# A change to a kernel

A Trainium2 kernel in Tile. Each change is traced through the code before it is run; then its result is given, and at the end why.

## The inputs

From the reference program:

~~~python
D_MODEL = 1024
BATCH = 1
SEQ = 512
DEPTH = 2
N_MIXERS = 2
HEAD_DIM = 64
N_MIX_HEADS = 12
N_MEM_HEADS = 4
MEM_LEN = 256
D_MIX = N_MIX_HEADS * HEAD_DIM
D_MEM = N_MEM_HEADS * HEAD_DIM
D_CAT = D_MIX + D_MEM
D_FF = -(-8 * D_MODEL // (3 * 256)) * 256
N_REL_BUCKETS = 32
REL_MAX_EXACT = 16
REL_MAX_DIST = 2048
Q_BLOCK = 128
NSA_KV_HEADS = 2
NSA_GROUP = N_MIX_HEADS // NSA_KV_HEADS
CMP_LEN = 32
CMP_STRIDE = 16
CMP_HIDDEN = 256
SEL_BLOCK = 64
N_SEL = 16
WINDOW = 512
N_BRANCH = 3
FORCE_BONUS = 1e4
NSA_IN = D_MIX + 6 * NSA_KV_HEADS * HEAD_DIM + N_MIX_HEADS * N_BRANCH + D_MEM
Q_LORA = 256
KV_LORA = 128
IDX_HEADS = 8
IDX_DIM = 64
DSA_TOPK = 256
DSA_IN = Q_LORA + KV_LORA + IDX_DIM + IDX_HEADS + D_MEM
N_NSA_LAYERS = (DEPTH + 1) // 2
N_DSA_LAYERS = DEPTH // 2
NEG = -1e30
EPS = 1e-6
kernel_name = 'hybrid_nsa_dsa_memory_trunk'
~~~

The reference program's inputs, by name, type and shape:

~~~text
x: float32 [1, 512, 1024]
mem: float32 [1, 256, 1024]
rel_bias: float32 [32, 12]
norm_mix: float32 [2, 1024]
norm_ffn: float32 [2, 1024]
norm_mem: float32 [2, 1024]
w_mem_kv: float32 [2, 1024, 512]
w_out: float32 [2, 1024, 1024]
ffn_gate: float32 [2, 1024, 2816]
ffn_up: float32 [2, 1024, 2816]
ffn_down: float32 [2, 2816, 1024]
nsa_w_in: float32 [1, 1024, 1828]
nsa_gate_b: float32 [1, 36]
nsa_cmp_pos_k: float32 [1, 32, 64]
nsa_cmp_pos_v: float32 [1, 32, 64]
nsa_cmp_k_w1: float32 [1, 2048, 256]
nsa_cmp_k_b1: float32 [1, 256]
nsa_cmp_k_w2: float32 [1, 256, 64]
nsa_cmp_k_b2: float32 [1, 64]
nsa_cmp_v_w1: float32 [1, 2048, 256]
nsa_cmp_v_b1: float32 [1, 256]
nsa_cmp_v_w2: float32 [1, 256, 64]
nsa_cmp_v_b2: float32 [1, 64]
dsa_w_in: float32 [1, 1024, 712]
dsa_q_norm: float32 [1, 256]
dsa_kv_norm: float32 [1, 128]
dsa_w_q_up: float32 [1, 256, 768]
dsa_w_uk: float32 [1, 128, 12, 64]
dsa_w_uv: float32 [1, 128, 12, 64]
dsa_w_q_idx: float32 [1, 256, 512]
dsa_kidx_norm: float32 [1, 64]
norm_final: float32 [1024]
~~~

## The kernel

This version passes the check below. Parts that the changes do not touch are left out, as marked.

~~~python
import math
from contextlib import ExitStack
import concourse.bass as bass
import concourse.tile as tile
from concourse import mybir
from concourse._compat import with_exitstack
F32 = mybir.dt.float32
F32R = mybir.dt.float32r
AF = mybir.ActivationFunctionType
OP = mybir.AluOpType
AX = mybir.AxisListType
PSUM = bass.MemoryType.PSUM
T, D, NT, KD = 512, 1024, 4, 8
H, DH, NMEM, MEML = 12, 64, 4, 256
DFF = 2816
NEG = -1e30
EPS = 1e-6
NB, MAXD, EXACT = 32, 2048, 16
RW = 640
SW = 512
CW = 912
NCMP, CL, CS, CHID = 31, 32, 16, 256
# ... lines 23 to 29 stand in the diff
PTM = 100000
SBE = 2
PTE = 2
TKO = (1,2,3)
SB0 = 4
SB1 = 3
PT0 = 3
PT1 = 2
OT = 2
BANKS = dict(s=2, t=3, o=2, f=1)
# ... lines 40 to 43 left out
PP0 = ("s","t","oo","fot","st")
PH0 = ("s","t","o","f","st")
PF = ("sst","","","t","t","o","f")
LAG = 3
# ... lines 48 to 54 left out
PT = ("st","t","","fst","o")
# ... lines 56 to 59 left out
PRE_ = (0,0,0,1)
# ... lines 61 to 84 left out
def _pool(tc, **k):
    return tc.tile_pool(**({} if 'space' in k else dict(reuse_waits='tile')), **k)
@with_exitstack
def tile_trunk(ctx: ExitStack, tc: tile.TileContext, A, out):
    nc = tc.nc
    dve, act, pool, pe, dma = nc.vector, nc.scalar, nc.gpsimd, nc.tensor, nc.sync.dma_start
    const = ctx.enter_context(_pool(tc, name="const", bufs=1))
    big = ctx.enter_context(_pool(tc, name="big", bufs=1))
    dram = ctx.enter_context(_pool(tc, name="dram", bufs=1, space=bass.MemoryType.DRAM))
    uid = [0]
    WP = {}
    def weights(wb, rb=2, over=False):
# ... lines 97 to 102 left out
        WP.update(es=es, w=wb, r=rb, p=es.enter_context(tc.tile_pool(name=nm("wp"), bufs=1, side="right", reuse_waits="tile")))
    HS = {}
    def hslots(fp, order):
        HS.update(fp=fp, order=order, n=0)
    def hslot(dt=F32R):
        tag = HS["order"][HS["n"] % len(HS["order"])]
        HS["n"] += 1
        where = HS["fp"] if tag == "hx" else WP["h"]
        return where.tile([128, 1024], dt, name=nm("hh"), tag=tag, bufs=2)
    class Two:
        def __init__(self, a, b):
            self.t = a, b
        def __getitem__(self, at):
            p, k, n = at
            if isinstance(k, slice):
                return self.t[k.start // 4][p, 0:k.stop - k.start, n]
            return self.t[k // 4][p, k % 4, n]
    class Lent:
        def __init__(self, own, lent):
            self.own, self.lent = own, lent
        def tile(self, shape, dt, name=None, tag=None, bufs=1):
            if tag in self.lent:
                where, tag, bufs = self.lent[tag]
                return where.tile(shape, dt, name=name, tag=tag, bufs=bufs)
            return self.own.tile(shape, dt, name=name, tag=tag, bufs=bufs)
    def nm(s):
        uid[0] += 1
        return f"{s}_{uid[0]}"
    def f(ap):
        return ap.bitcast(F32)
    def small(shape, tag, bufs=4):
        return const.tile(shape, F32, name=nm(tag), tag=tag, bufs=bufs)
    ident = const.tile([128, 128], F32, name="ident")
    pool.iota(ident, pattern=[[1, 128]], base=0, channel_multiplier=-1, allow_small_or_imprecise_dtypes=True)
    dve.tensor_scalar(ident, ident, 0.0, None, op0=OP.is_equal)
# ... lines 138 to 145 left out
    def bank(role):
        tags = PS[role]
        PS[role] = tags[1:] + tags[:1]
        return psum.tile([128, 512], F32, name=nm(role), tag=tags[0], bufs=BANKS[tags[0]])
    def phase(s, t, o, f, x, X="", Z=""):
        PS.update(s=s, t=t, o=o, f=f, x=x, X=X, Z=Z)
    def bcast_rows(src, n, dst):
        dma(dst, bass.AP(tensor=src.tensor, offset=src.offset, ap=[[0, dst.shape[0]], [1, n]]))
    def gain(src, where, bufs=1):
        g = where.tile([128, D], F32, name=nm("g"), tag="g", bufs=bufs)
        bcast_rows(src, D, g)
        return g
    def row_rstd(src, scr):
        ss = small([128, 1], "ss")
        act.activation(scr, src, AF.Square, accum_out=ss)
        r = small([128, 1], "rstd")
        pool.tensor_scalar(r, ss, 1.0 / D, EPS, op0=OP.mult, op1=OP.add)
        pool.tensor_tensor(r, r, mhalf[:, 0:1], op=OP.pow)
        return r
    def norm_steps(g, np_, use, by_pool, use_half=None):
        part = {}
        def pre(t):
            sq = np_.tile([128, 512], F32, name=nm("sq"), tag="sq", bufs=1)
# ... lines 169 to 172 left out
        def after(t):
            xn = np_.tile([128, D], F32, name=nm("xn"), tag="xn", bufs=2)
            s1 = small([128, 1], "ss2")
# ... lines 176 to 193 left out
    def scale_row(src, r, g, dst, by_pool=(0, 0)):
        for j in range(2):
            scale_half(src, r, g, dst, j, by_pool[j])
    def split(src, hi, lo):
        act.copy(hi, src)
        dve.tensor_sub(lo, src, f(hi))
    def to_T(src, hi, lo, t):
        for k0 in (0, 4):
            p = bank("x")
            for k in range(4):
                pe.transpose(p[:, k * 128:(k + 1) * 128], src[:, (k0 + k) * 128:(k0 + k + 1) * 128], ident)
            q = slice(t * 128, (t + 1) * 128)
            split(p.rearrange("p (k q) -> p k q", k=4), hi[:, k0:k0 + 4, q], lo[:, k0:k0 + 4, q])
    def split_pool(src, hi, lo):
        pool.tensor_scalar(hi, src, 1.0, 0.0, op0=OP.mult, op1=OP.add)
        pool.tensor_sub(lo, src, f(hi))
    def split_ap(src, hi, lo):
        act.copy(hi, src)
        pool.tensor_sub(lo, src, f(hi))
    ENG = split, split_ap, split_pool
    def wpieces(rv, by_col, eng=split):
        a, b = rv.shape[1], rv.shape[2]
        out_ = []
        if by_col:
            cuts = [(slice(None), slice(c, min(b, c + 128))) for c in range(0, b, 128)]
        else:
            st = max(1, 1024 // b)
            cuts = [(slice(c, min(a, c + st)), slice(None)) for c in range(0, a, st)]
        for ca, cb in cuts:
            v = rv[:, ca, cb]
            m = v.shape[1] * v.shape[2]
            hi, lo = [WP["p"].tile([128, 1024], F32R, name=nm(x), tag=x, bufs=WP["w"])
                      for x in ("whi", "wlo")]
            h, l = [x[:, :m].rearrange("p (a b) -> p a b", b=v.shape[2]) for x in (hi, lo)]
            eng(v, h, l)
# ... lines 229 to 238 stand in the diff
        dma(rv, src)
        return wpieces(rv, by_col, eng)
    def mm3(o, ah, al, bh, bl, start, stop):
        pe.matmul(o, ah, bh, start=start, stop=False)
        pe.matmul(o, ah, bl, start=False, stop=False)
        pe.matmul(o, al, bh, start=False, stop=stop)
    def proj_T(xh, xl, nk, W, n, evac, N=512, tag="f", eng=split, where=None):
        step = min(512, 1024 // nk // 128 * 128)
        for c0 in range(0, n, step):
            cn = min(step, n - c0)
            ws = wsplit(W[:, c0:c0 + cn].rearrange("(k p) c -> p k c", p=128), True, where, eng=eng)
            for m, (wh, wl) in enumerate(ws):
                o = bank(tag)[:, :N]
                for k in range(nk):
                    mm3(o, wh[:, k], wl[:, k], xh[:, k, :N], xl[:, k, :N], k == 0, k == nk - 1)
                evac(c0 // 128 + m, o)
    def proj_tok(xh, xl, nk, load, n, evac, step, nt=NT, tag="f"):
        ks = []
        for k0 in range(0, nk, step):
            ks += [(wh[:, j, :], wl[:, j, :]) for wh, wl in load(k0, min(step, nk - k0)) for j in range(wh.shape[1])]
        for t in range(nt):
            s = slice(t * 128, (t + 1) * 128)
            o = bank(tag)[:, :n]
            for k, (wh, wl) in enumerate(ks):
                mm3(o, xh[:, k, s], xl[:, k, s], wh, wl, k == 0, k == nk - 1)
            evac(t, o)
    def rows(W, where=None, eng=split):
        return lambda k0, kn: wsplit(W[k0 * 128:(k0 + kn) * 128, :].rearrange("(k p) c -> p k c", p=128), False,
                                     where, eng=eng)
# ... lines 268 to 273 left out
    def dup_hl(p, hi, lo):
        for s in (slice(0, 64), slice(64, 128)):
            act.copy(hi[s], p)
            dve.tensor_sub(lo[s], p, f(hi[s]))
    scrd = dram.tile([H, RW], F32, name="relrow")
    skd = dram.tile([H, 128, SW], F32, name="relskew")
    def build_rows(rp):
        rb = rp.tile([NB, H], F32, name="rb")
        dma(rb, A["rel_bias"])
# ... lines 283 to 294 left out
        pool.iota(pc, pattern=[[0, 1]], base=0, channel_multiplier=1, allow_small_or_imprecise_dtypes=True)
        dve.tensor_scalar(bk, bk, pc, None, op0=OP.is_equal)
        p = bank("o")
        pe.matmul(p[:H], rb, bk, start=True, stop=True)
        row = rp.tile([H, RW], F32, name="row")
        dve.memset(row[:, T:], NEG)
        dve.tensor_copy(row[:, :T], p[:H])
        dma(scrd, row)
    def build_skew():
        a = scrd[:]
# ... lines 305 to 315 stand in the diff
        def ek(m, p):
            for s in range(2):
                dup_hl(p[s * 64:(s + 1) * 64], kmh[:, 2 * m + s, :], kml[:, 2 * m + s, :])
        proj_T(mt[0], mt[1], KD, W[:, 0:256], 256, ek, N=MEML, eng=ENG[MWK[i][0]], where=where)
        def ev(t, p):
            v = p.rearrange("p (h d) -> p h d", h=NMEM)
            if f32:
                act.copy(vm[:, t], v)
                return
            act.copy(vm[t][:, :, 0:64], v)
            dve.tensor_sub(vm[t][:, :, 64:128], v, f(vm[t][:, :, 0:64]))
        proj_tok(mt[0], mt[1], KD, rows(W[:, 256:512], where, ENG[MWK[i][1]]), 256, ev, 4, nt=2)
    def o_evac(o, odd, st, work, dsth, dstl, n, bufs=1):
        s = slice(64, 128) if odd else slice(0, 64)
        if not odd:
            st["tmp"] = work.tile([128, n], F32, name=nm("otmp"), tag="otmp", bufs=bufs)
            st["cf"] = work.tile([128, n], F32, name=nm("ocat"), tag="ocat", bufs=bufs)
        act.copy(st["tmp"][s], o[64:128, :n])
        dve.tensor_add(st["cf"][s], o[0:64, :n], st["tmp"][s])
        if odd:
            split(st["cf"], dsth, dstl)
    def pt_piece(work, blocks, bufs, by_pool=False, wide=4):
        p = bank("t")
        n = len(blocks)
        for j, b in enumerate(blocks):
            pe.transpose(p[:, j * 128:(j + 1) * 128], b, ident)
        w = 128 * (wide or n)
        hi = work.tile([128, w], F32R, name=nm("pth"), tag="pth", bufs=bufs)
        lo = work.tile([128, w], F32R, name=nm("ptl"), tag="ptl", bufs=bufs)
# ... lines 345 to 367 left out
    def mem_attend(qm, kv, work, dst, f32=False):
        kmh, kml, vm = kv
        for pr in range(2):
            for hp in range(2):
# ... lines 372 to 394 left out
                st = {}
# ... lines 396 to 417 left out
    def head_attend(nb, pr, q, kh, kl, v, M, fac, neg, identr, o, started, work, sbb, ptb, wide=4, rows_=None):
# ... lines 419 to 427 left out
        for j in range(2):
# ... lines 429 to 435 left out
            for brs, rh, rl in groups:
                p = bank("s")
                wd = n * len(brs)
                pv = p[:, :wd]
# ... lines 440 to 484 left out
    def out_units(stage, W, cat, mcat, res, eng=split_pool, pre=None, after=None, between=None, catA=None, where=None):
        def load(half):
            ws = []
            for k in stage[::2]:
                src = W[k * 128:(k + 2) * 128, half * 512:(half + 1) * 512]
                ws += wsplit(src.rearrange("(k p) c -> p k c", p=128), False, eng=eng)
            return [(wh[:, j, :], wl[:, j, :]) for wh, wl in ws for j in range(wh.shape[1])]
        def one(half, t, ks):
            s = slice(t * 128, (t + 1) * 128)
            cs = slice(half * 512, (half + 1) * 512)
            o = bank("f")
            for j, k in enumerate(stage):
                xh, xl = [(mcat[x][:, k - 6, s] if mcat and k >= 6 else
                           catA[x][:, k, s] if catA and k < 2 else cat[x][:, k, s]) for x in range(2)]
                mm3(o, xh, xl, ks[j][0], ks[j][1], j == 0, j == len(stage) - 1)
            if where:
                c = where.tile([128, 512], F32, name=nm("rad"), tag="rad", bufs=RAB)
                act.copy(c, o)
                pool.tensor_add(res[t][:, cs], c, res[t][:, cs])
            else:
                dve.tensor_add(res[t][:, cs], o, res[t][:, cs])
        if after is None:
            for half in range(2):
                ks = load(half)
                for t in range(NT):
                    one(half, t, ks)
                    yield
        else:
            both = [load(half) for half in range(2)]
            between()
            for t in range(NT):
                one(0, t, both[0])
                pre(t)
                one(1, t, both[1])
                after(t)
# ... lines 520 to 692 stand in the diff
        for _ in g:
            pass
    rs_slot = big.tile([128, NT, D], F32, name="res", tag="res")
    res = [rs_slot[:, t, :] for t in range(NT)]
    kvd = [dram.tile([128, n], F32, name=f"kv1{j}") for j, n in enumerate((1024, 1024, 512))]
    with ExitStack() as L0:
        weights(WB0)
        phase(*PP0)
        W0 = A["nsa_w_in"][0]
        lp = L0.enter_context(_pool(tc, name="l0", bufs=1))
# ... lines 703 to 707 left out
        gates = lp.tile([128, NT, 36], F32, name="gates")
        C = lp.tile([128, 3, NT, 4, 32], F32, name="C")
        pool.memset(C, NEG)
        xh = big.tile([128, KD, T], F32R, name="xh0", tag="xh")
        xl = big.tile([128, KD, T], F32R, name="xl0", tag="xl")
        def p_q(m):
            proj_T(xh, xl, KD, W0[:, m * 128:(m + 1) * 128], 128,
                   lambda _, p: stack_hl(p, 0.125, [qs[2 * m], qs[2 * m + 1]]), eng=ENG[PQE[m]])
        with ExitStack() as MA:
            mp = MA.enter_context(_pool(tc, name="ma", bufs=1))
            kv0 = [mp.tile([128, NMEM, MEML], F32R, name=n) for n in ("kmh", "kml")]
            kv0.append([mp.tile([128, NMEM, 128], F32R, name=f"vm{t}") for t in range(2)])
            with _pool(tc, name="st", bufs=1) as sp:
                xm, rs = [], []
# ... lines 722 to 726 left out
                    scr = sp.tile([128, D], F32, name=nm("xn"), tag="xn", bufs=2)
# ... lines 728 to 734 left out
                for t in range(NT):
                    xn = sp.tile([128, D], F32, name=nm("xn"), tag="xn", bufs=2)
# ... lines 737 to 753 left out
            def e_raw(m, p):
                for g in range(2):
                    for par in range(2):
                        src = p[g * 64:(g + 1) * 64, :].rearrange("p (u j a) -> p a j u", a=2, j=8)[:, par]
# ... lines 758 to 763 left out
            proj_T(xh, xl, KD, W0[:, 1572:1828], 256, lambda m, p: stack_hl(p, 0.125, qm[2 * m:2 * m + 2]),
                   eng=ENG[PRE_[1]])
# ... lines 766 to 875 left out
            def cbias(c):
                for h in range(4 * c, 4 * c + 4):
# ... lines 878 to 880 left out
                    for x in range(NT):
                        n = (T - 1 - 31 - 128 * x) // 16 + 1
                        src = bass.AP(tensor=a.tensor, offset=a.offset + 31 + 128 * x, ap=[a.ap[0], [16, n]])
# ... lines 884 to 892 left out
            drain(ma)
        lq = L0.enter_context(_pool(tc, name="lq", bufs=1))
        qs.update({h: lq.tile([128, T], F32R, name=f"qs{h}") for h in range(4, H)})
# ... lines 896 to 936 left out
        with _pool(tc, name="work0", bufs=1) as work:
            units = iter(())
            stages = ST0
            st = [{}, {}]
            for h in range(H):
                g = h // 6
                steps1(ORDH[h])
                if h == 4:
                    cat = [big.tile([128, KD, T], F32R, name=f"cat0{x}", tag=n) for x, n in enumerate(("xh", "xl"))]
                if h in stages:
                    drain(units)
                    units = out_units(stages[h], A["w_out"][0], cat, mcat, res, catA=catA)
                M = lp.tile([128, T], F32, name=nm("M"), tag="M", bufs=2)
                skew(M, h, T)
                for pr in range(2):
                    c = slice(pr * 256, (pr + 1) * 256)
                    o = bank("o")[:, :256]
# ... lines 954 to 963 left out
                    o_evac(o, h % 2, st[pr], work, *[(catA if h < 4 else cat)[x][:, h // 2, c] for x in range(2)], 256, OT)
                    next(units, None)
            drain(units)
    W1_ = A["dsa_w_in"][0]
    keep = ctx.enter_context(_pool(tc, name="keep", bufs=1))
    wi = keep.tile([128, NT, 8], F32, name="wi")
    sco = {1: keep.tile([128, 256], F32, name="sco1")}
    with ExitStack() as F:
        ng = F.enter_context(_pool(tc, name="npf0", bufs=1))
# ... lines 973 to 979 stand in the diff
            gu0.append(gu_load(0, fp, 0))
        X, to_X = x_halves(fp)
        phase(*PL0)
        drain(out_units(STL0, A["w_out"][0], cat, None, res, split,
                        *norm_steps(gain(A["norm_ffn"][0], np_), np_, to_X, NSP), before_ffn))
        phase(*PF)
# ... lines 986 to 992 stand in the diff
            b = big.tile([128, 4096], F32R, name="s1fl", tag="fl")
            cqh, cql = [b[:, j * 1024:(j + 1) * 1024].rearrange("p (a q) -> p a q", a=2) for j in range(2)]
            ckh, ckl, kih, kil = [b[:, 2048 + j * T:2048 + (j + 1) * T] for j in range(4)]
            LA["lat"] = cqh, cql, ckh, ckl, kih, kil
            cn2, gq, rl2 = [ip.tile([128, n], F32, name=f"in1{x}", tag=x) for n, x in ((1024, "a"), (1024, "b"), (512, "c"))]
            scr = gq[:, 512:768]
            bcast_rows(A["dsa_q_norm"][0], 256, gq[:, 0:256])
            bcast_rows(A["dsa_kv_norm"][0], 128, gq[:, 256:384])
            bcast_rows(A["dsa_kidx_norm"][0], 64, gq[:, 384:448])
            secs = [(0, 256), (256, 128), (384, 64)]
            def e_in(t, p):
                ss = small([128, 3], "ss3")
                for j, (a, n) in enumerate(secs):
                    act.activation(scr[:, :n], p[:, a:a + n], AF.Square, scale=float(n) ** -0.5, accum_out=ss[:, j:j + 1])
                r = small([128, 3], "rstd3")
                pool.tensor_scalar(r, ss, 1.0, EPS, op0=OP.mult, op1=OP.add)
                pool.tensor_tensor(r, r, mhalf[:, 0:3], op=OP.pow)
                cn = cn2[:, t % 2 * 512:(t % 2 + 1) * 512]
                for j, (a, n) in enumerate(secs):
                    k = 2 if j == 2 else 1
                    dve.scalar_tensor_tensor(cn[:, a:a + k * n].rearrange("p (k n) -> p k n", k=k),
                                             p[:, None, a:a + n].to_broadcast([128, k, n]), r[:, j:j + 1],
                                             gq[:, None, a:a + n].to_broadcast([128, k, n]), op0=OP.mult, op1=OP.mult)
                dve.tensor_scalar(wi[:, t, :], p[:, 448:456], 8.0 ** -0.5 * 64.0 ** -0.5, None, op0=OP.mult)
                p2 = bank("t")
                for j in (3, 0, 1, 2):
                    pe.transpose(p2[:, j * 128:(j + 1) * 128], cn[:, j * 128:(j + 1) * 128], ident)
                q = slice(t * 128, (t + 1) * 128)
                split(p2[:, 384:512], kih[:, q], kil[:, q])
                split(p2[:, 0:256].rearrange("p (a q) -> p a q", a=2), cqh[:, :, q], cql[:, :, q])
                split(p2[:, 256:384], ckh[:, q], ckl[:, q])
            hl_ = big.tile([128, 8, T], F32R, name="qi", tag="fh")
            qi = [hl_[:, h, :] for h in range(8)]
            LA["qi"] = qi
            def scores(i, by_pool, where=None):
                n = (i + 1) * 128
                for h in range(8):
                    o = bank("s")[:, :n]
# ... lines 1031 to 1033 left out
                    if where is None:
                        rl = rl2[:, h % 2 * 256:(h % 2 + 1) * 256]
                    else:
                        rl = where.tile([128, T], F32, name=nm("rl"), tag="rl", bufs=RL)
                    act.activation(rl[:, :n], o, AF.Relu)
                    w = wi[:, i, h:h + 1]
                    if by_pool:
                        d = sco[i] if h == 0 else rl[:, :n]
                        pool.tensor_scalar(d, rl[:, :n], w, 0.0, op0=OP.mult, op1=OP.add)
                        if h:
                            pool.tensor_add(sco[i], sco[i], rl[:, :n])
                    elif h == 0:
                        dve.tensor_scalar(sco[i], rl[:, :n], w, None, op0=OP.mult)
                    else:
                        dve.scalar_tensor_tensor(sco[i], rl[:, :n], w, sco[i], op0=OP.mult, op1=OP.add)
# ... lines 1049 to 1068 stand in the diff
                o = bank("f")[:, :456]
                for k, (wh, wl) in enumerate(ks):
                    mm3(o, xh[:, k, s], xl[:, k, s], wh, wl, k == 0, k == KD - 1)
                e_in(t, o)
                if t % 2:
                    q_half(t // 2)
                if t == 1:
                    scores(1, SP1)
            return each
# ... lines 1078 to 1091 stand in the diff
        phase(*PP1)
        lp = L1.enter_context(_pool(tc, name="l1", bufs=1))
        cqh, cql, ckh, ckl, kih, kil = LA["lat"]
        xh, xl = LA["x"]
        identr = lp.tile([128, 128], F32R, name="identr")
        dve.tensor_copy(identr, ident)
        neg = [None] + [lp.tile([128, (i + 1) * 128], F32R, name=f"neg{i}") for i in range(1, NT)]
        with ExitStack() as EARLY:
            ep = EARLY.enter_context(tc.tile_pool(name="early1", bufs=1, side="right", reuse_waits="tile"))
            qm = [ep.tile([128, T], F32R, name=f"qm1{h}") for h in range(NMEM)]
            sco.update({i: ep.tile([128, (i + 1) * 128], F32, name=f"sco{i}") for i in (2, 3)})
            IDX = ExitStack()
            ep = IDX.enter_context(tc.tile_pool(name="idx", bufs=1, side="right", reuse_waits="tile"))
            def topk(i):
                for r in range(TOPK // 8):
# ... lines 1107 to 1109 left out
                    if r % 4 == 3:
                        yield
                dve.tensor_scalar(neg[i], sco[i], -2e38, NEG, op0=OP.is_gt, op1=OP.mult)
            def values():
                wv = A["dsa_w_uv"][0].rearrange("r h d -> r (h d)")
                ws = wsplit(wv.rearrange("r (a c) -> r a c", a=2), False)
                vhl = [(h_[:, j, :], l_[:, j, :]) for h_, l_ in ws for j in range(h_.shape[1])]
                for t in range(NT):
                    q = slice(t * 128, (t + 1) * 128)
                    for a in range(2):
                        p = bank("f")[:, :384]
                        mm3(p, ckh[:, q], ckl[:, q], vhl[a][0], vhl[a][1], True, True)
                        pv = p.rearrange("p (h d) -> p h d", d=64)
# ... lines 1123 to 1142 left out
            cat = [big.tile([128, KD, T], F32R, name=f"cat1{x}", tag=n) for x, n in enumerate(("xh", "xl"))]
# ... lines 1144 to 1149 left out
            work = EARLY.enter_context(tc.tile_pool(name="mwork1", bufs=1, side="right", reuse_waits="tile"))
            heads = {}
            def prep(m):
# ... lines 1153 to 1166 left out
                raw = wraw(128)[:, :128]
                dma(raw, A["dsa_w_uk"][0].rearrange("r h d -> r (h d)")[:, m * 128:(m + 1) * 128])
                wd = raw.rearrange("p (s d) -> p s d", s=2)[:, :, None, :].to_broadcast([128, 2, 2, 64])
                wh = w.tile([128, 2, 2, 64], F32R, name=nm("ukh"), tag="ukh", bufs=1)
                wl = w.tile([128, 2, 2, 64], F32R, name=nm("ukl"), tag="ukl", bufs=1)
                split_pool(wd, wh, wl)
                for s in range(2):
# ... lines 1174 to 1176 left out
                    pv = p.rearrange("p (k b n) -> p k b n", b=1, n=128)
# ... lines 1178 to 1189 left out
            st = [None, None]
# ... lines 1191 to 1210 left out
            def early():
                for m in range(EH // 2):
                    prep(m)
                    yield
                    for h in (2 * m, 2 * m + 1):
                        part(h, 0, WE_, SBE, PTE, 1, 3)
                        yield
            def select():
                for i in TKO:
                    yield from topk(i)
            todo = dict(t=select(), v=values(), m=mem_attend(qm, kv1, work, [x[:, 6:8, :] for x in cat], True), h=early())
            if UNITS:
                todo["u"] = out_units((6, 7), A["w_out"][1], cat, None, res, where=work if RAB else None)
            for step in ORDL:
                next(todo[step], None)
            for step in "vmhtu":
                drain(todo.get(step, ()))
        phase(*PH1)
        units = iter(())
        stages = ST1
        with _pool(tc, name="work1", bufs=1) as work:
            for h in range(H):
                s = h % 2
                if s == 0 and max(h + 2, EH) < H and h + 2 >= EH:
                    prep(h // 2 + 1)
                if h in stages:
                    drain(units)
                    units = out_units(stages[h], A["w_out"][1], cat, None, res)
                for pr in range(1 if h < EH else 0, 2):
                    part(h, pr, work, SB1, PT1, OT)
                    next(units, None)
            drain(units)
        del WE_
    with ExitStack() as F:
# ... lines 1245 to 1251 stand in the diff
            gu0.append(gu_load(1, fp, 0))
        X, to_X = x_halves(fp)
        phase(*PL1)
        drain(out_units(STL1, A["w_out"][1], cat, None, res, split,
                        *norm_steps(gain(A["norm_ffn"][1], np_), np_, to_X, NSP), before_ffn))
        phase(*PF)
        gfin = gain(A["norm_final"], np_)
        def out_half(t, xn, j):
            c = slice(j * 512, (j + 1) * 512)
            dma(out[0, t * 128:(t + 1) * 128, c], xn[:, c])
        ffn(1, fp, gu0, X, res,
            lambda: norm_steps(gfin, np_, None, (0, 0), out_half))
    WP["es"].close()
_INS = ['x', 'mem', 'rel_bias', 'norm_mix', 'norm_ffn', 'norm_mem', 'w_mem_kv', 'w_out', 'ffn_gate', 'ffn_up',
        'ffn_down', 'nsa_w_in', 'nsa_gate_b', 'nsa_cmp_pos_k', 'nsa_cmp_pos_v', 'nsa_cmp_k_w1', 'nsa_cmp_k_b1',
# ... lines 1267 to 1286 left out
~~~

## The check

Each version is built for the chip and then run in the instruction-level simulator with its race detector on. The run must end, and the outputs must be finite and agree with the reference within bounds. A version can fail by a data race, a semaphore race, a deadlock, NaN or inf, wrong values, a read of memory that it has not written, or a refusal by the build. The simulator fills memory that was never written with NaN and refuses most reads of bytes that still belong to an earlier tile. Tile gives a tile its slot at its first write; tiles of one tag take their slots in the order in which the code first writes them, while other ready work may be reordered; a deadlock over slots is found when the kernel is built.

## Change 1, to the kernel above

~~~diff
--- before.py
+++ after.py
@@ -23,7 +23,9 @@
 TOPK = 128
 WB0 = 3
 WBH0 = 2
-WBF = 4
+WBF = 3
+CHUNK = (2, 5, 3, 4)
+RQ = 6
 WB1 = 2
 EH = 6
 WE = 6
@@ -229,10 +231,12 @@
             out_.append((h, l))
         return out_
     def wraw(n, where=None):
+        assert n <= 1024
         if where is not None:
-            return where.tile([128, 2048], F32, name=nm("rawb"), tag="rawb", bufs=2)
-        assert n <= 1024
+            return rq(where)
         return WP["p"].tile([128, 1024], F32, name=nm("raw"), tag="raw", bufs=WP["r"])
+    def rq(fp, dt=F32):
+        return fp.tile([128, 1024], dt, name=nm("rq"), tag="rq", bufs=RQ)
     def wsplit(src, by_col, where=None, eng=split):
         a, b = src.shape[1], src.shape[2]
         rv = wraw(a * b, where)[:, :a * b].rearrange("p (a b) -> p a b", b=b)
@@ -305,11 +309,11 @@
         dma(skd, bass.AP(tensor=a.tensor, offset=a.offset + 127, ap=[[RW, H], [-1, 128], [1, SW]]))
     def skew(dst, h, n, a=0):
         dma(dst, skd[h, :, a:a + n])
-    def mem_kv(i, xm, rs, wk, kv, mt, f32=False, where=None):
+    def mem_kv(i, xm, rs, wk, kv, mt, f32=False, where=None, inplace=False):
         kmh, kml, vm = kv
         g = gain(A["norm_mem"][i], wk)
         for t in range(2):
-            xn = wk.tile([128, D], F32, name=nm("xn"), tag="xn", bufs=2)
+            xn = xm[t] if inplace else wk.tile([128, D], F32, name=nm("xn"), tag="xn", bufs=2)
             scale_row(xm[t], rs[t], g, xn, MSP[i])
             to_T(xn, mt[0], mt[1], t)
         W = A["w_mem_kv"][i]
@@ -520,173 +524,180 @@
                 yield
     def ctile(fp, tag):
         return fp.tile([128, 512], F32, name=nm(tag), tag=tag, bufs=1)
+    def dtile(fp, tag, dt=F32):
+        return fp.tile([128, 2048], dt, name=nm(tag), tag=tag, bufs=1)
     def x_halves(fp):
-        fh, fl, th, tl = [big.tile([128, 2 if n == "fl" else 4, 4, 256], F32R, name=nm("X" + n), tag=n)
-                          for n in ("fh", "fl", "xh", "xl")]
-        X = dict(B11=fh[:, 0:2], B21=fh[:, 2:4], B22=fl[:, 0:2], T1=th[:, 0:2], T3=th[:, 2:4], T2=tl[:, 0:2],
-                 T4=tl[:, 2:4])
-        own = []
+        fh, fl, th, tl = [big.tile([128, 4, 4, 256], F32R, name=nm("X" + n), tag=n) for n in ("fh", "fl", "xh", "xl")]
+        X = dict(B11=fh[:, 0:2], B21=fh[:, 2:4], B22=fl[:, 0:2], B12=fl[:, 2:4], T1=th[:, 0:2], T3=th[:, 2:4],
+                 T2=tl[:, 0:2], T4=tl[:, 2:4])
+        X["dhi"] = fl[:, 2:4].rearrange("p a k q -> p (a k q)")
+        F_ = {}
         def use(t, xn):
-            if not own:
-                own.extend(WP["p"].tile([128, 4, 256], F32, name=nm("xf"), tag=x, bufs=WP["w"]) for x in ("whi", "wlo"))
-            f11, f21 = own
+            if not F_:
+                for tag, names in (("dlo", ("B11", "B21")), ("draw", ("B12", "B22"))):
+                    d = dtile(fp, tag).rearrange("p (a k q) -> p a k q", a=2, k=4)
+                    F_.update({n: d[:, j] for j, n in enumerate(names)})
             q = slice(t % 2 * 128, (t % 2 + 1) * 128)
-            for k0 in (0, 4):
+            for j in range(2):
                 p = bank("x")
                 for k in range(4):
-                    pe.transpose(p[:, k * 128:(k + 1) * 128], xn[:, (k0 + k) * 128:(k0 + k + 1) * 128], ident)
+                    pe.transpose(p[:, k * 128:(k + 1) * 128], xn[:, (4 * j + k) * 128:(4 * j + k + 1) * 128], ident)
                 pv = p.rearrange("p (k q) -> p k q", k=4)
-                if t < 2:
-                    d = X["B21" if k0 else "B11"]
-                    split(pv, d[:, 0, :, q], d[:, 1, :, q])
-                    act.copy((f21 if k0 else f11)[:, :, q], pv)
-                elif k0 == 0:
-                    f12, t1, t3, t2, t4 = [ctile(fp, n).rearrange("p (k q) -> p k q", k=4)
-                                           for n in ("e", "c11", "c12", "c22", "c21")]
-                    dve.tensor_sub(t1, f11[:, :, q], pv)
-                    act.copy(f12, pv)
-                else:
-                    dve.scalar_tensor_tensor(t2, t1, -1.0, pv, op0=OP.mult, op1=OP.subtract)
-                    dve.tensor_sub(t3, pv, f12)
-                    d = X["B22"]
-                    split(pv, d[:, 0, :, q], d[:, 1, :, q])
-                    dve.scalar_tensor_tensor(t4, t2, -1.0, f21[:, :, q], op0=OP.mult, op1=OP.subtract)
-                    for n, x, eng in (("T2", t2, split), ("T1", t1, split_ap), ("T3", t3, split), ("T4", t4, split_ap)):
-                        eng(x, X[n][:, 0, :, q], X[n][:, 1, :, q])
+                n = f"B{j + 1}{t // 2 + 1}"
+                split(pv, X[n][:, 0, :, q], X[n][:, 1, :, q])
+                act.copy(F_[n][:, :, q], pv)
+        def sums():
+            f11, f12, f21, f22 = [F_[n] for n in ("B11", "B12", "B21", "B22")]
+            dve.tensor_sub(f11, f11, f12)
+            dve.tensor_sub(f12, f22, f12)
+            dve.scalar_tensor_tensor(f22, f11, -1.0, f22, op0=OP.mult, op1=OP.subtract)
+            split(f22, X["T2"][:, 0], X["T2"][:, 1])
+            split(f11, X["T1"][:, 0], X["T1"][:, 1])
+            dve.scalar_tensor_tensor(f21, f22, -1.0, f21, op0=OP.mult, op1=OP.subtract)
+            split(f12, X["T3"][:, 0], X["T3"][:, 1])
+            split(f21, X["T4"][:, 0], X["T4"][:, 1])
+        X["sums"] = sums
         return X, use
     def gu_load(i, fp, c):
-        cs = slice(c * 256, (c + 1) * 256)
-        R = fp.tile([128, 2, 8, 2, 128], F32, name=nm("rawb"), tag="rawb", bufs=2)
-        for m, n in enumerate(("ffn_gate", "ffn_up")):
-            dma(R[:, m].rearrange("p k i c -> p k (i c)"), A[n][i][:, cs].rearrange("(k p) c -> p k c", p=128))
+        R = []
+        for m in range(2):
+            for j in range(2):
+                r = rq(fp).rearrange("p (m k c) -> p m k c", m=2, k=4)
+                for g, n in enumerate(("ffn_gate", "ffn_up")):
+                    dma(r[:, g], A[n][i][j * 512:(j + 1) * 512, c * 256 + m * 128:c * 256 + m * 128 + 128]
+                        .rearrange("(k p) c -> p k c", p=128))
+                R.append(r)
         return R
-    def gu_unit(i, fp, c, R, X, hh, hl):
-        A11, A12, A21, A22 = R[:, :, 0:4, 0, :], R[:, :, 4:8, 0, :], R[:, :, 0:4, 1, :], R[:, :, 4:8, 1, :]
+    def piece(src, pair=None):
+        hi, lo = pair or [WP["p"].tile([128, 1024], F32R, name=nm(x), tag=x, bufs=WP["w"]) for x in ("whi", "wlo")]
+        hi, lo = [x.rearrange("p (m k c) -> p m k c", m=2, k=4) for x in (hi, lo)]
+        split(src, hi, lo)
+        return hi, lo
+    def prod(o, w, x, first):
+        xh, xl = x[:, 0], x[:, 1]
+        for m in range(2):
+            oc = o[:, m * 256:(m + 1) * 256]
+            for k in range(4):
+                a, b = w[0][:, m, k], w[1][:, m, k]
+                pe.matmul(oc, a, xh[:, k], start=first and m == 0 and k == 0, stop=False, skip_group_check=True)
+                pe.matmul(oc, a, xl[:, k], start=False, stop=False, skip_group_check=True)
+                pe.matmul(oc, b, xh[:, k], start=False, stop=m == 1 and k == 3, skip_group_check=True)
+    G, U = slice(0, 256), slice(256, 512)
+    def hid(m, half, o, d, sign, hh, hl):
+        act.activation(d[:, G], o[:, G], AF.Silu, scale=sign)
+        if sign > 0:
+            dve.tensor_mul(d[:, U], o[:, U], d[:, G])
+        else:
+            dve.scalar_tensor_tensor(d[:, U], o[:, U], -1.0, d[:, G], op0=OP.mult, op1=OP.mult)
+        q = slice(m * 512 + half * 256, m * 512 + half * 256 + 256)
+        split(d[:, U], hh[:, q], hl[:, q])
+    def gu_plain(fp, R, X, hh, hl):
+        w = [piece(r) for r in R[:3]]
+        w.append(piece(R[3], [rq(fp, F32R) for _ in range(2)]))
+        for half in range(2):
+            for m in range(2):
+                o = bank("X")
+                for j in range(2):
+                    prod(o, w[2 * m + j], X[f"B{j + 1}{half + 1}"], j == 0)
+                hid(m, half, o, ctile(fp, ("c11", "c21")[m]), 1.0, hh, hl)
+                yield
+    def gu_unit(fp, R, X, hh, hl):
+        A11, A12, A21, A22 = R
         xb = bank("X")
-        st = {}
-        def piece(src):
-            hi, lo = [WP["p"].tile([128, 2, 4, 128], F32R, name=nm(x), tag=x, bufs=WP["w"]) for x in ("whi", "wlo")]
-            split(src, hi, lo)
-            return hi, lo
-        def prod(o, w, x, first):
-            xh, xl = X[x][:, 0], X[x][:, 1]
-            for m in range(2):
-                oc = o[:, m * 256:(m + 1) * 256]
-                for k in range(4):
-                    a, b = w[0][:, m, k], w[1][:, m, k]
-                    pe.matmul(oc, a, xh[:, k], start=first and m == 0 and k == 0, stop=False,
-                              skip_group_check=True)
-                    pe.matmul(oc, a, xl[:, k], start=False, stop=False, skip_group_check=True)
-                    pe.matmul(oc, b, xh[:, k], start=False, stop=m == 1 and k == 3, skip_group_check=True)
-        def hid(m, half, g, u, sign):
-            d = ctile(fp, "c21") if m == 1 and half == 0 else None
-            sg, h = (d[:, 0:256], d[:, 256:512]) if d is not None else (g, u)
-            act.activation(sg, g, AF.Silu, scale=sign)
-            if sign > 0:
-                dve.tensor_mul(h, u, sg)
-            else:
-                dve.scalar_tensor_tensor(h, u, -1.0, sg, op0=OP.mult, op1=OP.mult)
-            q = slice(m * 512 + half * 256, m * 512 + half * 256 + 256)
-            split(h, hh[:, q], hl[:, q])
-        G, U = slice(0, 256), slice(256, 512)
-        prod(xb, piece(A11), "B11", True)
+        prod(xb, piece(A11), X["B11"], True)
         c11 = ctile(fp, "c11")
         act.copy(c11, xb)
-        yield
+        yield 1
         z = bank("Z")
-        prod(z, piece(A12), "B21", True)
+        prod(z, piece(A12), X["B21"], True)
         dve.tensor_add(c11, z, c11)
-        hid(0, 0, c11[:, G], c11[:, U], 1.0)
-        yield
+        hid(0, 0, c11, c11, 1.0, hh, hl)
+        yield 2
         s1 = fp.tile([128, 2, 4, 128], F32, name=nm("S"), tag="S", bufs=1)
-        pool.tensor_add(s1, A21, A22)
-        pool.tensor_add(A21, A11, A21)
-        pool.tensor_add(A11, s1, A11)
-        pool.tensor_add(A12, A11, A12)
-        prod(xb, piece(A11), "T2", False)
+        dve.tensor_add(s1, A21, A22)
+        dve.tensor_add(A21, A11, A21)
+        dve.tensor_add(A11, s1, A11)
+        prod(xb, piece(A11), X["T2"], False)
         c12 = ctile(fp, "c12")
         act.copy(c12, xb)
-        yield
+        yield 6
         z = bank("Z")
-        prod(z, piece(s1), "T1", True)
+        prod(z, piece(s1), X["T1"], True)
         c22 = ctile(fp, "c22")
         act.copy(c22, z)
+        dve.tensor_add(A12, A11, A12)
+        yield 5
+        prod(xb, piece(A21), X["T3"], False)
+        dve.tensor_add(c22, xb, c22)
+        hid(1, 1, c22, c22, -1.0, hh, hl)
+        yield 7
+        prod(z, piece(A12), X["B22"], False)
+        dve.tensor_add(c12, z, c12)
+        hid(0, 1, c12, c12, 1.0, hh, hl)
+        yield 3
+        prod(xb, piece(A22), X["T4"], False)
+        hid(1, 0, xb, ctile(fp, "c21"), -1.0, hh, hl)
+        yield 4
+    def tiles_of(hs):
+        return [[x[j][:, m * 512:(m + 1) * 512] for x in hs for m in range(2)] for j in range(2)]
+    def down_w(i, fp, a, b, half, his, los):
+        src = A["ffn_down"][i][a * 256:b * 256, half * 512:(half + 1) * 512]
+        raw = dtile(fp, "draw")
+        dma(raw[:, :(b - a) * 1024].rearrange("p (k c) -> p k c", c=512), src.rearrange("(k p) c -> p k c", p=128))
+        for j in range(b - a):
+            split(raw[:, j * 1024:(j + 1) * 1024], his[j], los[j])
+        return [(his[k // 2][:, k % 2 * 512:(k % 2 + 1) * 512], los[k // 2][:, k % 2 * 512:(k % 2 + 1) * 512])
+                for k in range(2 * (b - a))]
+    def down_mm(t, half, ks, hh, hl, res):
+        s, cs = slice(t * 128, (t + 1) * 128), slice(half * 512, (half + 1) * 512)
+        p = bank("s")
+        for k, (wh, wl) in enumerate(ks):
+            mm3(p, hh[k][:, s], hl[k][:, s], wh, wl, k == 0, k == len(ks) - 1)
+        dve.tensor_add(res[t][:, cs], p, res[t][:, cs])
+    def halves_of(x):
+        return [x[:, j * 1024:(j + 1) * 1024] for j in range(2)]
+    def down_chunks(i, fp, a, b, half, hs, X, res):
+        ks = down_w(i, fp, a, b, half, halves_of(X["dhi"]), halves_of(dtile(fp, "dlo", F32R)))
         yield
-        prod(xb, piece(A21), "T3", False)
-        dve.tensor_add(c22, xb, c22)
-        hid(1, 1, c22[:, G], c22[:, U], -1.0)
-        yield
-        prod(z, piece(A12), "B22", False)
-        dve.tensor_add(c12, z, c12)
-        hid(0, 1, c12[:, G], c12[:, U], 1.0)
-        yield
-        prod(xb, piece(A22), "T4", False)
-        hid(1, 0, xb[:, G], xb[:, U], -1.0)
-        yield
-    def ffn(i, fp, gu0, X, res, fin, early=None, other=None):
-        Wd = A["ffn_down"][i]
-        parts = [(0, 3), (3, 6), (6, 9), (9, 11)]
-        for pi, (a, b) in enumerate(parts):
-            hs = []
-            units = []
-            if other and pi == 1:
+        hh, hl = tiles_of(hs)
+        for t in (2, 3, 0, 1):
+            down_mm(t, half, ks, hh, hl, res)
+            yield
+    def ffn(i, fp, gu0, X, res, fin, early=None, other=None, mt=None):
+        parts = [(0, 1), (1, 3), (3, 5), (5, 7), (7, 9), (9, 11)]
+        part_of = {c: pi for pi, (a, b) in enumerate(parts) for c in range(a, b)}
+        hs = {}
+        for c in range(parts[-1][1]):
+            hs[c] = hslot(), hslot()
+            R = gu_load(i, fp, c) if c else gu0[0]
+            if c == 0:
+                drain(gu_plain(fp, R, X, *hs[c]))
+                X["sums"]()
+                continue
+            if c == 2 and other:
                 other()
-            for c in range(a, b):
-                hs.append((hslot(), hslot()))
-                R = gu_load(i, fp, c) if c else gu0[0]
-                u = gu_unit(i, fp, c, R, X, *hs[-1])
-                if c == 0:
-                    next(u)
-                    next(u)
-                    units.append(u)
-                    continue
-                if c == 1:
-                    next(u)
-                    next(u)
-                    drain(units.pop())
-                drain(u)
-            hh, hl = [[x[j][:, m * 512:(m + 1) * 512] for x in hs for m in range(2)] for j in range(2)]
-            last = pi == len(parts) - 1
-            nk = 2 * (b - a)
-            if last:
-                assert nk <= 4
-                both = []
-                for half in range(2):
-                    src = Wd[a * 256:b * 256, half * 512:(half + 1) * 512]
-                    both.append([(wh[:, j, :], wl[:, j, :])
-                                 for wh, wl in wsplit(src.rearrange("(k p) c -> p k c", p=128), False, fp)
-                                 for j in range(wh.shape[1])])
-                pre, after = fin()
-                each = early(fp) if early else lambda t: None
-                for t in range(NT):
-                    s = slice(t * 128, (t + 1) * 128)
-                    for half in range(2):
-                        cs = slice(half * 512, (half + 1) * 512)
-                        p = bank("s")
-                        for k, (wh, wl) in enumerate(both[half]):
-                            mm3(p, hh[k][:, s], hl[k][:, s], wh, wl, k == 0, k == nk - 1)
-                        dve.tensor_add(res[t][:, cs], p, res[t][:, cs])
-                        (after if half else pre)(t)
-                    if t >= LAG:
-                        each(t - LAG)
-                for t in range(NT - LAG, NT):
-                    each(t)
-                return
+            pi = part_of[c]
+            a, b = parts[pi - 1] if pi > 1 else parts[0]
+            half = c - parts[pi][0]
+            chunks = down_chunks(i, fp, a, b, half, [hs[k] for k in range(a, b)], X, res)
+            for step in gu_unit(fp, R, X, *hs[c]):
+                if step == 1 or step in CHUNK:
+                    next(chunks)
+            drain(chunks)
+        a, b = parts[-1]
+        both = [down_w(i, fp, a, b, 0, *[[rq(fp, F32R) for _ in range(2)] for _ in range(2)]),
+                down_w(i, fp, a, b, 1, halves_of(X["dhi"]), halves_of(dtile(fp, "dlo", F32R)))]
+        hh, hl = tiles_of([hs[c] for c in range(a, b)])
+        pre, after = fin()
+        each = early(fp) if early else lambda t: None
+        for t in range(NT):
             for half in range(2):
-                cs = slice(half * 512, (half + 1) * 512)
-                acc = [bank("s") for t in range(NT)]
-                for k0 in range(0, nk, 4):
-                    kn = min(4, nk - k0)
-                    src = Wd[a * 256 + k0 * 128:a * 256 + (k0 + kn) * 128, cs]
-                    ws = wsplit(src.rearrange("(k p) c -> p k c", p=128), False, fp)
-                    ks = [(wh[:, j, :], wl[:, j, :]) for wh, wl in ws for j in range(wh.shape[1])]
-                    for t in range(NT):
-                        s = slice(t * 128, (t + 1) * 128)
-                        for j, (wh, wl) in enumerate(ks):
-                            k = k0 + j
-                            mm3(acc[t], hh[k][:, s], hl[k][:, s], wh, wl, k == 0, k == nk - 1)
-                        if k0 + kn == nk:
-                            dve.tensor_add(res[t][:, cs], acc[t], res[t][:, cs])
+                down_mm(t, half, both[half], hh, hl, res)
+                (after if half else pre)(t)
+            if t >= LAG:
+                each(t - LAG)
+        for t in range(NT - LAG, NT):
+            each(t)
     def norm_to(g, hi, lo, np_):
         return norm_steps(g, np_, lambda t, xn: to_T(xn, hi, lo, t), NSP)
     def drain(g):
@@ -973,7 +984,7 @@
         ip = F.enter_context(_pool(tc, name="inp", bufs=1))
         fp = F.enter_context(_pool(tc, name="ffn0", bufs=1))
         np_ = Lent(ng, dict(xn=(fp, "hx", 2), sq=(fp, "S", 1)))
-        hslots(fp, ("raw", "whi", "hx", "hx", "wlo", "raw", "whi", "wlo"))
+        hslots(fp, ("raw", "raw", "whi", "whi", "wlo", "wlo", "hx", "hx"))
         gu0 = []
         def before_ffn():
             weights(WBF, over=True)
@@ -986,7 +997,8 @@
         LA = {}
         def fin():
             LA["x"] = [big.tile([128, KD, T], F32R, name=f"x1{n}", tag=n) for n in ("xh", "xl")]
-            return norm_to(gain(A["norm_mix"][1], np_), *LA["x"], np_)
+            nl = Lent(ng, dict(xn=(WP["h"], "wlo", 2), sq=(fp, "c12", 1)))
+            return norm_to(gain(A["norm_mix"][1], ng), *LA["x"], nl)
         def in_proj(fp):
             phase(*PT)
             xh, xl = LA["x"]
@@ -1049,20 +1061,30 @@
                 pool.affine_select(out=sco[i][:, i * 128:n], in_=sco[i][:, i * 128:n], pattern=[[-1, 128]],
                                    compare_op=OP.is_ge, fill=NEG, base=0, channel_multiplier=1)
             LA["scores"] = scores
-            ws = [w for k0 in (0, 4)
-                  for w in wsplit(W1_[k0 * 128:(k0 + 4) * 128, 0:456].rearrange("(k p) c -> p k c", p=128), False, fp)]
-            ks = [(wh[:, j, :], wl[:, j, :]) for wh, wl in ws for j in range(wh.shape[1])]
-            raw = fp.tile([128, 2048], F32, name=nm("rawb"), tag="rawb", bufs=2)[:, :1024]
+            ks = []
+            for k0 in (0, 4):
+                raw = dtile(fp, "draw")[:, :1824].rearrange("p (k c) -> p k c", c=456)
+                dma(raw, W1_[k0 * 128:(k0 + 4) * 128, 0:456].rearrange("(k p) c -> p k c", p=128))
+                for k in (0, 2):
+                    if k0 + k < 6:
+                        pair = [WP["p"].tile([128, 1024], F32R, name=nm(x), tag=x, bufs=WP["w"]) for x in ("whi", "wlo")]
+                    else:
+                        pair = [WP["h"].tile([128, 1024], F32R, name=nm("w3"), tag="whi", bufs=2) for _ in range(2)]
+                    pair = [x[:, :912].rearrange("p (k c) -> p k c", c=456) for x in pair]
+                    split(raw[:, k:k + 2, :], *pair)
+                    ks += [(pair[0][:, j, :], pair[1][:, j, :]) for j in range(2)]
+            raw = rq(fp)
             dma(raw.rearrange("p (a c) -> p a c", a=2), A["dsa_w_q_idx"][0].rearrange("(a p) c -> p a c", p=128))
-            wq = fp.tile([128, 2, 2, 512], F32R, name=nm("rawb"), tag="rawb", bufs=2)
-            split(raw.rearrange("p (a c) -> p a c", a=2), wq[:, 0], wq[:, 1])
+            wq = [x.rearrange("p (a c) -> p a c", a=2)
+                  for x in (rq(fp, F32R), fp.tile([128, 1024], F32R, name=nm("S"), tag="S", bufs=1))]
+            split(raw.rearrange("p (a c) -> p a c", a=2), *wq)
             def q_half(u):
                 s = slice(u * 256, (u + 1) * 256)
                 for m in range(4):
                     o = bank("f")[:, :256]
                     c = slice(m * 128, (m + 1) * 128)
                     for k in range(2):
-                        mm3(o, wq[:, 0, k, c], wq[:, 1, k, c], cqh[:, k, s], cql[:, k, s], k == 0, k == 1)
+                        mm3(o, wq[0][:, k, c], wq[1][:, k, c], cqh[:, k, s], cql[:, k, s], k == 0, k == 1)
                     stack_hl(o, 1.0, [q[:, s] for q in qi[2 * m:2 * m + 2]])
             def each(t):
                 s = slice(t * 128, (t + 1) * 128)
@@ -1078,14 +1100,15 @@
         def mem_kv1():
             kp = [ip.tile([128, NMEM, MEML], F32R, name=f"km1{n}", tag=n) for n in "ab"]
             kp.append(ip.tile([128, 2, NMEM, 64], F32, name="vm1", tag="c"))
-            xm = fp.tile([128, 4, D], F32, name="memx1", tag="rawb", bufs=2)
-            mt = [Two(*[hslot().rearrange("p (k q) -> p k q", k=4) for _ in range(2)]) for _ in range(2)]
-            dma(xm[:, 0:2], A["mem"][0].rearrange("(t p) d -> p t d", p=128))
-            rs = [row_rstd(xm[:, t], xm[:, 2 + t]) for t in range(2)]
-            mem_kv(1, [xm[:, t] for t in range(2)], rs, np_, kp, mt, True, fp)
+            xm = [rq(fp) for _ in range(2)]
+            for t in range(2):
+                dma(xm[t], A["mem"][0, t * 128:(t + 1) * 128])
+            rs = [row_rstd(xm[t], fp.tile([128, 1024], F32, name=nm("S"), tag="S", bufs=1)) for t in range(2)]
+            mem_kv(1, xm, rs, ng, kp, mt, True, fp, True)
             for d, x in zip(kvd[:2], kp):
                 dma(d, f(x.rearrange("p a b -> p (a b)")))
             dma(kvd[2], kp[2].rearrange("p t h d -> p (t h d)"))
+        mt = [Two(*[hslot().rearrange("p (k q) -> p k q", k=4) for _ in range(2)]) for _ in range(2)]
         ffn(0, fp, gu0, X, res, fin, in_proj, mem_kv1)
     with ExitStack() as L1:
         weights(WB1)
@@ -1245,7 +1268,7 @@
         ng = F.enter_context(_pool(tc, name="npf1", bufs=1))
         fp = F.enter_context(_pool(tc, name="ffn1", bufs=1))
         np_ = Lent(ng, dict(xn=(fp, "hx", 2), sq=(fp, "S", 1)))
-        hslots(fp, ("hx", "hx", "raw", "whi", "wlo", "raw", "whi", "wlo"))
+        hslots(fp, ("raw", "raw", "whi", "whi", "wlo", "wlo", "hx", "hx"))
         gu0 = []
         def before_ffn():
             weights(WBF, over=True)
~~~

### Trace

1. Hunks in order.
- Constants: `WBF` 4 to 3, new `CHUNK`, `RQ = 6`.
- `wraw` with `where` now returns an `rq` tile, 4 KiB, six slots.
- `mem_kv` gains `inplace`.
- The FFN block is rewritten: `dtile` tags `draw`/`dlo`, `x_halves` with `B12` in `fl[:, 2:4]`, `sums`, `gu_load` into four `rq` tiles, `gu_plain` for c=0, a `gu_unit` yielding step numbers, `down_chunks`, and `ffn` with six parts.
- `hslots` orders change in both layers.
- `fin` moves `xn` to `WP["h"]` tag `wlo` and `sq` to `c12`.
- `in_proj` loads weights through `draw`, with one pair from `WP["h"]` tag `whi`; `wq` becomes two tiles.
- `mem_kv1` uses `rq` tiles, and `mt` is taken before `ffn`.

2. Schedule of parts. Parts are (0,1),(1,3),(3,5),(5,7),(7,9),(9,11). c=1 and c=2 give pi=1, a,b=(0,1), half 0 and 1. c=5 and c=6 give pi=3 and part (3,5). c=9 and c=10 give (7,9), and the tail does (9,11). Every part gets both halves once. Unit steps come as 1,2,6,5,7,3,4. `next(chunks)` fires at 1 (weights), then at 2,5,3,4 for t=2,3,0,1, which is exactly the five yields.

3. Are hidden tiles overwritten before the down product reads them? Layer 0 takes `mt` on raw,raw,whi,whi, then c0 wlo, c1 hx, c2 raw, c3 whi, c4 wlo, c5 hx, c6 raw, c7 whi, c8 wlo, c9 hx, c10 raw. c2's tiles are first written by `gu_unit`, after `other()` has written and read `mt`. c4 reuses c0, consumed in c1 and c2. c5 reuses c1, consumed in c3 and c4. c9 reuses c5, consumed in c7 and c8. `nl` reuses c8's wlo and the last weight pair reuses c7's whi, both consumed by c10. Layer 1 ends with c9 on whi and c10 on wlo, while `xn` takes hx, c7's, already consumed. Each reuse follows its last reader in code order, so the slot waits point backwards.

4. Can `rq` deadlock with six slots? c=0 holds four raws and the two F32R tiles of `R[3]`, six in all; the raws go free after their splits, which need nothing later. At c=2 four R tiles are loaded, then two `xm`, again six, and `wsplit` wants a seventh before `gu_unit` frees any R. The `xm` tiles are last read by the transposes in `mem_kv`, all before `proj_T`, thanks to `xn = xm[t] if inplace`. Two slots therefore return, and each raw is freed by its own split. In the tail `both[0]` holds four, then `raw` and `wq[0]` make six, with `wq[1]` on `S`. Nothing asks for a seventh.

5. `whi`/`wlo` with three slots: `gu_plain` keeps three pairs plus the `rq` pair, which fits. `mem_kv`'s `proj_tok` keeps two. `in_proj` takes pairs for k=0,2,4 and the fourth (k=6) from `WP["h"]`. This closes.

6. Values. `R` is ordered (m,j), so `A11, A12, A21, A22 = R` matches the removed slices: k 0:4 or 4:8, column block 0 or 1. `gu_plain` uses `w[2 * m + j]` with `B{j+1}{half+1}`, a plain block product. `sums` gives f11 = B11-B12 = T1, f12 = B22-B12 = T3, f22 = -T1-B22 = T2, f21 = -T2-B21 = T4, as the removed `t1..t4`. T2 is split before f21 needs it, and f22 is not overwritten. The `A12` addition moved after the `T2` product, but still follows its first `piece` and the final `A11`. The signs in `hid` are unchanged.

7. Accumulation. `start` is set only at m=0, k=0 of a first product. The Trainium skill's PSUM page says that the flag clears bits over the whole bank for the quadrants written, so the m=1 columns overwrite and later products add. `xb` runs B11, T2, T3, T4 in one bank; `z` runs T1 then B22, and `c22` is copied between. X is tag o (two slots) and Z tag f (one), and each z is drained before the next. Engine reads between are ordered by Tile.

8. Does `dhi` destroy a live operand? It is `B12`, read only by `gu_plain`, which is drained before c=1; `gu_unit` names B11, B21, B22 and the T parts. `draw` and `dlo` held the fp32 copies until `sums`, before the first `down_w`. In layer 0 `b` on `fl` is first written in `e_in`; with `LAG = 3`, `each(0)` comes after both `down_mm` calls at t=3. T slots share `xh`/`xl` with `cat`, but `sums` now follows `out_units` entirely.

9. Is every read written? `F_` receives all four blocks from t=0..3. `down_w` with b-a=1 fills `his[0]` and `los[0]` and returns k=0,1 only. `raw[:, :1824]` is filled by its DMA, and 912-column views cover both splits. `q_half`'s `wq` halves are written by one split. `mt` is covered for k 0..7.

10. Legality. The new adds are DVE on SBUF; `hid(1, 0, xb, ...)` has a single PSUM input per DVE instruction. Raw tiles reach `f()`, but `split_pool(wd, wh, wl)` already passes tiles. The `wraw` requests with `where` are 8·128 or 4·256, both 1024. `scale_half`'s body is left out; its in-place use is elementwise over one row.

11. Space in layer 0, bytes per partition: big 5·16384 = 81920; keep 1152; ng 4096; ip 10240; fp 24576+16384+8192+4096+8192 = 61440; `WP["p"]` 24576; `WP["h"]` at six tiles 24576. The sum is 208000 against about 212,800, leaving about 4,800 for the constants. `ident` is 512 and the small tags come to around 2 KiB; lines 138 to 145 are left out, so the margin is thin but no overflow follows from the printed lines.

12. Forecast: no fault follows. The riskiest new access is the seventh `rq` request inside `mem_kv1`, closed by `xn = xm[t] if inplace`. The residual doubt is the tight space.

Verdict before the run: it passes the check (chance of passing: 77 in 100).

### Result

The version passed the check. It also gave the right result on a Trainium2 chip.

## Why change 1 passed

A near version deadlocked:

~~~text
DeadlockException: Deadlock detected!
Tile sq_1227_7553 (needed by I-7555, InstActivation from kernel.py::172) is waiting for a slot of tag 'S' of pool 'ffn0' (bufs=1); all of that tag's slots are held by S_1225_7536.
Tile xn_1251_7684 (needed by I-7686, InstActivation from kernel.py::178) is waiting for a slot of tag 'wlo' of pool 'wp_238' (bufs=2); all of that tag's slots are held by xn_1231_7572, xn_1241_7628.
If the tiles on a line above must be live at the same time, raise bufs= for their tag or give some of them another tag.
  line 1306, in kernel: with _tile.TileContext(nc, schedule_with_timeline_sim=True) as tc:
~~~

From that version to this one:

~~~diff
--- before.py
+++ after.py
@@ -998,5 +998,5 @@
         def fin():
             LA["x"] = [big.tile([128, KD, T], F32R, name=f"x1{n}", tag=n) for n in ("xh", "xl")]
-            nl = Lent(ng, dict(xn=(WP["h"], "wlo", 2), sq=(fp, "S", 1)))
+            nl = Lent(ng, dict(xn=(WP["h"], "wlo", 2), sq=(fp, "c12", 1)))
             return norm_to(gain(A["norm_mix"][1], ng), *LA["x"], nl)
         def in_proj(fp):
~~~

The place where it could most easily break is the norm scratch in layer 0's tail. `early(fp)` runs `in_proj` before the token loop, and its `wq` puts the low half on tag `S`, which has one slot. `q_half` reads that tile in `each(1)` and `each(3)`; each of these needs the `x1` tokens that `after(t)` produces.

With `sq=(fp, "S", 1)`, `pre(0)` asks for `S` after `wq` holds it. The norm then waits for the last `q_half`, which waits for the norm. The message shows this: `sq_1227_7553` waits for tag `S` of `ffn0`, held by `S_1225_7536`, which is `wq[1]`: between the names 1225 and 1227 the code takes only one more, the bank of the first `down_mm`. The second wait, `xn_1251_7684` behind two `xn` tiles on `wlo`, is likely a consequence: those tiles cannot finish before the norm moves.

The passing version has `sq=(fp, "c12", 1)`. `c12` has the shape of `sq`, [128, 512] F32. Its last user before the norm is the last `gu_unit`, at `hid(0, 1, c12, c12, ...)`, and nothing in `in_proj` takes that tag, so every wait for it points backwards.

The rule fits Tile's slot order in the code and the message: a slot is freed only after its holder's last access, read or write.

The trace in hindsight. The forecast was right, but no step decided the real risk: step 1 lists "`sq` to `c12`", step 4 places `wq[1]` on `S`, and nothing tests one against the other.

Step 4 is false at "thanks to `xn = xm[t] if inplace`", repeated in step 12 as "closed by". Without that line `xm` would be read last by `scale_row`, also before `proj_T`, and `xn` would go to `wk`, not `rq`. The two slots return either way. What the line saves is two `xn` tiles in `ng`, 8192 bytes, more than step 11's margin of about 4,800.

The pass settles step 11's space doubt, which rested on left-out lines 138 to 145, and step 10's `scale_half`, whose body is left out.

To carry over. When a change lends a one-slot tag to a loop's scratch, list every tile on that tag whose last reader runs inside or after the loop, and check whether that reader needs what the loop produces.
